# A change to a kernel

A Trainium2 kernel in Tile. Each change is traced through the code before it is run; then its result is given, and at the end why.

## The inputs

From the reference program:

~~~python
D_MODEL = 1024
BATCH = 1
SEQ = 2048
DEPTH = 2
DEC_BATCH = 1
DEC_SEQ = 64
PAST_LEN = 256
CHUNK = 64
HEAD_DIM = 64
N_HEADS_A = 16
N_KV_A = 2
WINDOW_A = 128
PAST_CHUNKS_A = WINDOW_A // CHUNK
N_HEADS_B = 16
PAST_CHUNKS_B = 8
REL_CLIP_B = 128
T5_BUCKETS = 32
T5_MAX_DIST = 128
WIDTH_A = N_HEADS_A * HEAD_DIM
WIDTH_B = N_HEADS_B * HEAD_DIM
IN_A = 2 * WIDTH_A + 2 * N_KV_A * HEAD_DIM
IN_B = 2 * WIDTH_B + 2 * N_HEADS_B * HEAD_DIM
EPS = 1e-6
NEG_INF = -1e30
kernel_name = 'hybrid_streaming_swa_sink_chunkband_step'
_drawn_inputs = setup_inputs
def setup_inputs(seed: int = 0) -> dict:
    key = jax.random.key(seed)
    ks = jax.random.split(key, 20)
    f32 = jnp.float32
    la = min(WINDOW_A, PAST_LEN)
    lb = min(PAST_CHUNKS_B * CHUNK, PAST_LEN)
    nrm = lambda k, shape, s=1.0: (jax.random.normal(k, shape, f32) * s).astype(f32)
    return {
        'x_prompt': nrm(ks[0], (BATCH, SEQ, D_MODEL)),
        'x_sample': nrm(ks[1], (DEC_BATCH, DEC_SEQ, D_MODEL)),
        'cache_k_a': nrm(ks[2], (DEC_BATCH, la, N_KV_A, HEAD_DIM)),
        'cache_v_a': nrm(ks[3], (DEC_BATCH, la, N_KV_A, HEAD_DIM)),
        'cache_k_b': nrm(ks[4], (DEC_BATCH, lb, N_HEADS_B, HEAD_DIM)),
        'cache_v_b': nrm(ks[5], (DEC_BATCH, lb, N_HEADS_B, HEAD_DIM)),
        't5_table': nrm(ks[6], (T5_BUCKETS, N_HEADS_A), 0.3),
        'norm_a': 1.0 + nrm(ks[7], (D_MODEL,), 0.02),
        'w_in_a': nrm(ks[8], (D_MODEL, IN_A), D_MODEL ** -0.5),
        'q_norm_a': 1.0 + nrm(ks[9], (HEAD_DIM,), 0.02),
        'k_norm_a': 1.0 + nrm(ks[10], (HEAD_DIM,), 0.02),
        'sinks_a': nrm(ks[11], (N_HEADS_A,), 0.5),
        'w_out_a': nrm(ks[12], (WIDTH_A, D_MODEL), WIDTH_A ** -0.5),
        'norm_b': 1.0 + nrm(ks[13], (D_MODEL,), 0.02),
        'w_in_b': nrm(ks[14], (D_MODEL, IN_B), D_MODEL ** -0.5),
        'q_norm_b': 1.0 + nrm(ks[15], (HEAD_DIM,), 0.02),
        'k_norm_b': 1.0 + nrm(ks[16], (HEAD_DIM,), 0.02),
        'rel_bias_b': nrm(ks[17], (N_HEADS_B, 2 * REL_CLIP_B + 1), 0.3),
        'w_out_b': nrm(ks[18], (WIDTH_B, D_MODEL), WIDTH_B ** -0.5),
    }
def setup_inputs(seed=0):
    import zlib
    import numpy as np
    out = dict(_drawn_inputs(seed))
    spreads = {}
    factors = {'t5_table': 2.804,
     'norm_a': 2.834,
     'q_norm_a': 8.0,
     'sinks_a': 64.0,
     'norm_b': 2.726,
     'q_norm_b': 8.0,
     'rel_bias_b': 4.377}
    for name, (base, spread) in spreads.items():
        noise = np.random.default_rng([zlib.crc32(name.encode()), seed]).standard_normal(out[name].shape)
        drawn = base * np.exp(spread * noise) if base else spread * noise
        out[name] = __import__('jax').numpy.asarray(drawn.astype(out[name].dtype))
    for name, factor in factors.items():
        out[name] = (out[name] * factor).astype(out[name].dtype)
    return out
~~~

## The kernel

This version passes the check below. Parts that the changes do not touch are left out, as marked.

~~~python
import math
from contextlib import ExitStack
import concourse.bass as bass
import concourse.tile as tile
from concourse import mybir
from concourse.masks import make_identity
from concourse._compat import with_exitstack
F32 = mybir.dt.float32
F32R = mybir.dt.float32r
AF = mybir.ActivationFunctionType
ALU = mybir.AluOpType
AX = mybir.AxisListType
P = 128
D = 1024
KC = 8
SEQ = 2048
TS = 64
TOK = SEQ + TS
UT = 256
NU = SEQ // UT
NT = SEQ // P
NO = 8
OT = TOK // NO
HD = 64
CA = 128
CB = 256
EPS = 1e-6
BIG = 1e30
VL = 383
WB = 3
XB = 4
XN = 6
EARLY = 3
MORE = 4.7
WN = 13
AVG_A = 5.02
AL, AP_ = 1.6, 2
BL, BP_ = 1.6, 4
FR = 0.6
LA = False
LB = True
PACE_B = 2.51
QY = 1
QS = 0
NS = 4
@with_exitstack
def hybrid_encoder_kernel(
    ctx: ExitStack,
    tc: tile.TileContext,
    x0: bass.AP,
    w_kv_a: bass.AP,
    w_qg_a: bass.AP,
    w_o_a: bass.AP,
    w_in_b: bass.AP,
    w_o_b: bass.AP,
    norms: bass.AP,
    qk_gain: bass.AP,
# ... lines 58 to 77 left out
):
    nc = tc.nc
    cp = ctx.enter_context(tc.tile_pool(name="cp", bufs=1))
    sb = ctx.enter_context(tc.tile_pool(name="sb", bufs=2))
    pp = ctx.enter_context(tc.tile_pool(name="pp", bufs=2, space=bass.MemoryType.PSUM))
    dr = ctx.enter_context(tc.tile_pool(name="dr", bufs=1, space=bass.MemoryType.DRAM))
    uid = [0]
    def const(shape, name, dt=F32):
        return cp.tile(shape, dt, tag=name, name=name)
    def t(tag, shape, bufs=2, dt=F32):
        uid[0] += 1
        return sb.tile(shape, dt, tag=tag, name=f"{tag}_{uid[0]}", bufs=bufs)
    def psum(tag, cols, bufs, pool=None):
        uid[0] += 1
        return (pool or pp).tile([P, cols], F32, tag=tag, name=f"{tag}_{uid[0]}", bufs=bufs)
# ... lines 93 to 105 left out
    qsc = const([P, 2], "qsc")
# ... lines 107 to 111 left out
    held = {}
    def constants():
        load(qkg, qk_gain)
        load(sink, sinks.partition_broadcast(P))
        load(tab[:32], t5_table)
        held["oh"] = oh = t("res", [P, 2 * OT], 2)
        load(oh[:32, :VL], t5_onehot)
        load(kgr, k_gain_row.partition_broadcast(P))
        nc.vector.tensor_scalar(qsc, qkg[:, 0:2], -1.0, 1.0, op0=ALU.mult, op1=ALU.mult)
        nc.vector.tensor_scalar(ksc, qkg[:, 2:4], HD ** 0.5, 1.0, op0=ALU.mult, op1=ALU.mult)
        nc.vector.tensor_scalar(nsink, sink, -1.0, 1.0, op0=ALU.mult, op1=ALU.mult)
        nc.vector.tensor_scalar(kgr, kgr, HD ** 0.5, 1.0, op0=ALU.mult, op1=ALU.mult)
    vec = dr.tile([2, 16, P, VL], F32, tag="vec", name="vec")
    def behind(x, anchor):
        tc.add_manual_dep(
            x, anchor.name,
            mybir.DependencyInfo(mybir.DependencyClass.NoSync, mybir.DependencyReason.DATA),
            reason="order",
        )
    def bias_vectors_a():
        oh = held["oh"]
        ps = psum("pj", 512, 2)
        nc.tensor.matmul(ps[:16, :VL], tab[:32, :16], oh[:32, :VL], start=True, stop=True)
        held["va"] = va = t("res", [P, 2 * OT], 2)
        nc.vector.tensor_scalar(va[:16, :VL], ps[:16, :VL], -1.0, 1.0, op0=ALU.mult, op1=ALU.mult)
    def bias_vectors_b():
        held["vb"] = vb = t("res", [P, 2 * OT], 2)
        vr = t("res", [P, 2 * OT], 2)
        load(vr[:16, :257], rel_rev)
        nc.vector.memset(vb[:16, 0:127], 0.0)
        nc.vector.tensor_scalar(
            vb[:16, 127:383], vr[:16, 0:256], vr[:16, 0:1], -1.0, op0=ALU.subtract, op1=ALU.mult
        )
    def spread(layer, q):
        v = held[("va", "vb")[layer]]
        h = slice(4 * q, 4 * q + 4)
        st = store(vec[layer, h], v[h, :VL].unsqueeze(1).to_broadcast([4, P, VL]))
        if layer or q:
            behind(st.ins, held["last"])
    BT = const([P, 3 * 640], "BT")
    def bias_tile(layer, head):
        if layer == 0:
            b = BT[:, 256 * (head % 7) : 256 * (head % 7) + 256]
            near = b
        else:
            b = BT[:, 640 * (head % 3) : 640 * (head % 3) + 640]
            near = b[:, 384:640]
            if head < 3:
                nc.gpsimd.memset(b[:, 0:384], 0.0)
        src = vec[layer, head, 0, 127:128]
        load(near, bass.AP(tensor=src.tensor, offset=src.offset, ap=[[VL - 1, P], [1, 256]]))
        nc.gpsimd.memset(near[0:64, 192:256], BIG)
        if layer == 0 or head < 3:
            nc.gpsimd.memset(b[64:128, 0:64], BIG)
        return b
    def copy_caches(i):
        dst, src, n = (
            (ka_s, ck_a_rows[0], 64), (va_s, ck_a_rows[1], 64),
            (kb_s, ck_b_rows[0], 192), (vb_s, ck_b_rows[1], 192),
        )[i]
        behind(store(dst[0:n, :], src[64 : 64 + n, :]).ins, held["last"])
    units = [(u, UT, [(2 * u, 0, P), (2 * u + 1, P, P)]) for u in range(NU)]
    units.append((NU, TS, [(NT, 0, TS)]))
    order = units[:-2] + [units[-1], units[-2]]
    og = [dr.tile([P, KC, TOK], F32, tag=n, name=n) for n in ("oga", "ogb")]
    x1 = dr.tile([P, KC, TOK], F32, tag="x1", name="x1")
    class Item:
        pass
    class Background:
        def __init__(self):
            self.queue, self.anchors, self.cost, self.lazy = [], {}, 0.0, LA
        def put(self, cost, fn, urgent=False):
            it = Item()
            it.fn, it.cost, it.urgent = fn, cost, urgent
            if urgent:
                self.queue.insert(sum(q.urgent for q in self.queue), it)
            else:
                self.queue.append(it)
            self.cost += cost
            if not self.lazy:
                self.run(it)
            return it
        def anchor(self, *instructions):
            for r in instructions:
                self.anchors[r.ins.engine] = r.ins
        def run(self, it):
            if it.fn is None:
                return
            fn, it.fn = it.fn, None
            self.queue.remove(it)
            self.cost -= it.cost
            traced = nc.cur_bb.bb.instructions
            start = len(traced)
            fn()
            for x in traced[start:]:
                a = self.anchors.get(x.engine)
                if a is not None and self.lazy:
                    tc.add_manual_dep(
                        x, a.name,
                        mybir.DependencyInfo(mybir.DependencyClass.NoSync, mybir.DependencyReason.DATA),
                        reason="background",
                    )
        def drain(self, budget):
            while self.queue and budget > 0:
                budget -= self.queue[0].cost
                self.run(self.queue[0])
        def share(self, least, parts):
            self.drain(max(least, self.cost / parts))
    bg = Background()
    def load_weights(g, *specs):
        chunks, raws = [], []
        for src, C in specs:
            J = 512 // C
            for c in range(KC // J):
                chunks.append((src[c // 2, :, J * (c % 2) : J * (c % 2 + 1), :], C, J, J * c))
        def fetch():
            if len(raws) < len(chunks):
                src, C, J, _ = chunks[len(raws)]
                raw = t("wraw", [P, 512], WB)
                rv = raw.rearrange("p (k c) -> p k c", k=J)
                load(rv, src)
                raws.append(rv)
        def split(i, w):
            def fn():
                _, C, J, k0 = chunks[i]
                rv = raws[i]
                w.h = wh = t("wh", [P, J, C], WN, F32R)
                w.l = wl = t("wl", [P, J, C], WN, F32R)
                if g is None:
                    nc.scalar.copy(wh, rv)
                    nc.vector.tensor_tensor(wl, rv, wh.bitcast(F32), op=ALU.subtract)
                else:
                    for j in range(J):
                        s = gain[:, g, k0 + j : k0 + j + 1]
                        nc.scalar.activation(wh[:, j, :], rv[:, j, :], AF.Identity, scale=s)
                        nc.vector.scalar_tensor_tensor(
                            wl[:, j, :], rv[:, j, :], s, wh[:, j, :].bitcast(F32),
                            op0=ALU.mult, op1=ALU.subtract,
                        )
                fetch()
            return fn
        ws, todo = [], []
        for i, (_, C, J, k0) in enumerate(chunks):
            if k0 == 0:
                ws.append([])
            w = Item()
            todo.append((i, w))
            for j in range(J):
                ws[-1].append((w, j))
        def emit(m=len(chunks)):
            while len(raws) < min(WB, len(chunks)):
                fetch()
            for _ in range(min(m, len(todo))):
                i, w = todo.pop(0)
                w.item = bg.put(0.66, split(i, w))
        return ws, fetch, emit
    def weights_of(w, k):
        wt, j = w[k]
        bg.run(wt.item)
        return wt.h[:, j, :], wt.l[:, j, :]
    def load_act(src, o, T, squares=False, joint=False, lead=None):
        x = Item()
        x.parts, x.items, x.squares, x.sum = [], [], [], []
        raws = []
        def fetch():
            c = len(raws)
            if c < 4:
                raw = t("xraw", [P, 2 * OT], XB)
                rv = raw[:, : 2 * T].rearrange("p (k s) -> p k s", k=2)
                held["last"] = load(rv, src[:, 2 * c : 2 * c + 2, o : o + T]).ins
                raws.append(rv)
        def split(c):
            def fn():
                if len(raws) <= c:
                    bg.run(x.squares[c - XB])
                rv = raws[c]
                if joint:
                    xh = t("xh", [P, 2, 2 * T], XN, F32R)
                    nc.scalar.copy(xh[:, :, :T], rv)
                    nc.gpsimd.tensor_tensor(xh[:, :, T:], rv, xh[:, :, :T].bitcast(F32), op=ALU.subtract)
                    x.parts.append((xh, None))
                else:
                    xh = t("xh", [P, 2, T], XN, F32R)
                    xl = t("xl", [P, 2, T], XN, F32R)
                    nc.scalar.copy(xh, rv)
                    nc.gpsimd.tensor_tensor(xl, rv, xh.bitcast(F32), op=ALU.subtract)
                    x.parts.append((xh, xl))
                if not squares:
                    fetch()
            return fn
        def square(c):
            def fn():
                s2 = t("res", [P, 2 * OT], 2)[:, : 2 * T].rearrange("p (k s) -> p k s", k=2)
                nc.scalar.activation(s2, raws[c], AF.Square)
                part = t("sqr", [P, 2 * T if joint else T], 2)
                nc.vector.tensor_tensor(part[:, :T], s2[:, 0], s2[:, 1], op=ALU.add)
                if x.sum:
                    nc.vector.tensor_tensor(x.sum[0][:, :T], x.sum[0][:, :T], part[:, :T], op=ALU.add)
                else:
                    x.sum.append(part)
                if joint and c == 3:
                    nc.vector.tensor_copy(x.sum[0][:, T:], x.sum[0][:, :T])
                fetch()
            return fn
        for _ in range(XB):
            fetch()
            if lead is not None:
                lead()
        for c in range(4):
            x.items.append(bg.put(0.52, split(c)))
            if squares:
                x.squares.append(bg.put(0.7, square(c)))
        return x
    rr = [const([P, NT + 1], f"rms{l}") for l in range(2)]
    def token_scales(layer, unit, x):
        for q, q2 in zip(x.items, x.squares):
            bg.run(q)
            bg.run(q2)
        part = x.sum[0]
        _, T, tiles = unit
        ps = psum("tp", 512, 1)
        for i, (tt, t0, n) in enumerate(tiles):
            nc.tensor.matmul(ps[:, 2 * i : 2 * i + 2], part[:, i * P : (i + 1) * P], ones, start=True, stop=True)
        v = t("ms", [P, 4])
        w = len(tiles)
        nc.vector.tensor_scalar(
            v[:, : 2 * w], ps[:, : 2 * w], 1.0 / D, EPS, op0=ALU.mult, op1=ALU.add
        )
        tt = tiles[0][0]
        nc.gpsimd.tensor_tensor(
            rr[layer][:, tt : tt + w],
            v[:, : 2 * w].rearrange("p (i e) -> p i e", e=2)[:, :, 0],
            mhalf[:, :w],
            op=ALU.pow,
        )
    def project(tile_, xc, w, C, res, ps=None):
        tt, t0, n = tile_
        ps = ps or psum("pj", 512, 2)
        for k in range(KC):
            wh, wl = weights_of(w, k)
            xh, xl = xc.parts[k // 2]
            if xl is None:
                if k == 0:
                    nc.tensor.matmul(ps[:, :C], xh[:, k % 2, :], wh, start=True, stop=False)
                nc.tensor.matmul(ps[:n, :C], xh[:, k % 2, :n], wl, start=False, stop=False)
                if k > 0:
                    nc.tensor.matmul(ps[:, :C], xh[:, k % 2, :], wh, start=False, stop=k == KC - 1)
                cost = 2 * C / 2400
            else:
                xh, xl = (a[:, k % 2, t0 : t0 + n] for a in (xh, xl))
                nc.tensor.matmul(ps[:n, :C], xh, wh, start=k == 0, stop=False)
                nc.tensor.matmul(ps[:n, :C], xh, wl, start=False, stop=False)
                nc.tensor.matmul(ps[:n, :C], xl, wh, start=False, stop=k == KC - 1)
                cost = 3 * C / 2400
            if k < KC - 1:
                yield cost
        res.append(ps)
        return cost
    def scaled(layer, tt, n, dst, ps):
        sc = rr[layer][:, tt : tt + 1]
        if n == P:
            nc.scalar.activation(dst, ps, AF.Identity, scale=sc)
        else:
            nc.scalar.activation(dst[:n], ps[n:], AF.Identity, scale=sc[n:])
            nc.vector.scalar_tensor_tensor(dst[:n], ps[:n], sc[:n], dst[:n], op0=ALU.mult, op1=ALU.add)
    def evacuate(layer, tt, n, ps, C, G, b=None):
        a = t("pa", [P, 384], 4)
        scaled(layer, tt, n, a[:, : C - G], ps[:, : C - G])
        if not G:
            return a
        if b is not None:
            scaled(layer, tt, n, b[:, :G], ps[:, C - G : C])
            return a
        b = t("pb", [P, 256], 5)
        scaled(layer, tt, n, b[:, :G], ps[:, C - G : C])
        return a, b
    def head_norm(n, src):
        H = src.shape[1] // HD
        f = []
        def squares():
            sq = t("sq", [P, 256], 2)
            f.append(t("f", [P, 4], 3))
            fv = f[0][:n, :H]
            for h in range(H):
                c = slice(h * HD, (h + 1) * HD)
                nc.vector.tensor_tensor_reduce(
                    out=sq[:n, c], in0=src[:, c], in1=src[:, c], op0=ALU.mult, op1=ALU.add,
                    scale=1.0, scalar=HD * EPS, accum_out=fv[:, h : h + 1],
                )
            nc.gpsimd.tensor_tensor(fv, fv, mhalf[:n, :H], op=ALU.pow)
        def scale():
            fv = f[0][:n, :H]
            sv = src.rearrange("p (h d) -> p h d", d=HD)
            nc.vector.tensor_tensor(sv, sv, fv.unsqueeze(2).to_broadcast([n, H, HD]), op=ALU.mult)
        return [bg.put(0.15 * H, squares, True), bg.put(0.1 * H, scale, True)]
    def gate(n, g):
        def fn():
            W = g.shape[1]
            e = t("sq", [P, 256], 2)
            nc.scalar.activation(e[:n, :W], g, AF.Tanh, scale=0.5)
            nc.vector.scalar_tensor_tensor(g, e[:n, :W], 1.0, g, op0=ALU.add, op1=ALU.mult)
        return [bg.put(0.3, fn)]
    def split_v(n, src, vt):
        sv = src.rearrange("p (h d) -> p h d", d=HD)
        nc.scalar.copy(vt[:n, :, 0:HD], sv)
        nc.gpsimd.tensor_tensor(vt[:n, :, HD:P], sv, vt[:n, :, 0:HD].bitcast(F32), op=ALU.subtract)
    def store_kv(layer, n, kn, v, kdst, vdst):
        def fn():
            ko = t("ko", [P, 2 * HD], 1)
            nc.gpsimd.tensor_tensor(ko[:n], kn, kgr[:n, layer, :], op=ALU.mult)
            store(kdst, ko[:n])
            store(vdst, v)
        return bg.put(0.1, fn)
    KA = const([P, SEQ], "KA", F32R)
    KB = const([P, SEQ], "KB", F32R)
    VT = const([P, NT, 2, P], "VT", F32R)
    KSA = const([P, CB + TS], "KSA", F32R)
    KSB = const([P, CB + TS], "KSB", F32R)
    VS = const([P, 3, 2, P], "VS", F32R)
    def split_to(dst_hi, dst_lo, src, scale=None):
        if scale is None:
            a = nc.scalar.copy(dst_hi, src)
            b = nc.vector.tensor_tensor(dst_lo, src, dst_hi.bitcast(F32), op=ALU.subtract)
        else:
            a = nc.scalar.activation(dst_hi, src, AF.Identity, scale=scale)
            b = nc.vector.scalar_tensor_tensor(
                dst_lo, src, scale, dst_hi.bitcast(F32), op0=ALU.mult, op1=ALU.subtract
            )
        return a, b
    def load_cache(ktsrc, vsrc, C, both):
# ... lines 442 to 444 left out
        if both:
            split_to(KSA[0:64, 0:C], KSA[64:128, 0:C], raw[0:64, :C])
            split_to(KSB[64:128, 0:C], KSB[0:64, 0:C], raw[64:128, :C])
        else:
            load(r2[0:64, :C], ktsrc[64:128, :])
            split_to(KSA[0:64, 0:C], KSA[64:128, 0:C], raw[0:64, :C])
            split_to(KSB[0:64, 0:C], KSB[64:128, 0:C], r2[0:64, :C])
        rvv = rv[:, : C].rearrange("p (c h d) -> p c h d", h=2, d=HD)
        load(rvv, vsrc)
        nt = C // P
        for c in range(nt):
            split_to(VS[:, c, :, 0:HD], VS[:, c, :, HD:P], rvv[:, c])
    def transpose(out, in_):
        n = in_.shape[0]
        nc.tensor.transpose(out, in_, ident[:n, :n])
    halves = [slice(0, 64), slice(64, 128)]
    class Filler:
        def __init__(self):
            self.jobs, self.n, self.gen, self.done, self.total = [], -1, None, 0.0, 0.0
            self.attending = False
        def add(self, prefetch, weights, gen, early=True):
            j = Item()
            j.prefetch, j.weights, j.gen, j.early = prefetch, weights, gen, early
            self.jobs.append(j)
        def step(self):
            if self.gen is None:
                self.n += 1
                if self.n >= len(self.jobs):
                    return False
                if self.n == 0:
                    self.x = self.jobs[0].prefetch()
                    self.jobs[0].weights()
                for q in self.x.items:
                    bg.run(q)
                if self.n + 1 < len(self.jobs):
                    nxt = self.jobs[self.n + 1]
                    self.x = nxt.prefetch()
                    if nxt.weights is not None:
                        nxt.weights()
                if self.n + EARLY < len(self.jobs):
                    nxt = self.jobs[self.n + EARLY]
                    if nxt.weights is not None and nxt.early:
                        nxt.weights(WN - 8)
                self.gen = self.jobs[self.n].gen()
# ... lines 489 to 492 left out
            self.done += c
            if not self.attending:
                bg.drain(FR * c)
            return True
        def to(self, mark):
            while self.done < mark - 0.01 and self.step():
                pass
    filler = Filler()
    finished = {}
    def layer_a():
# ... lines 503 to 505 left out
        def add_unit(qd, unit):
# ... lines 507 to 513 left out
            def prefetch():
                lead = None
                if qd == 0 and u == 0:
                    (st.wkv, st.w[0]), lead, st.emit[0] = load_weights(0, (w_kv_a, 256), (w_qg_a[0], 512))
                st.x[qd, u] = x = load_act(x0, u * UT, T, qd == 0, T == TS, lead)
                return x
            def weights(*m):
                if qd not in st.emit:
                    (st.w[qd],), _, st.emit[qd] = load_weights(0, (w_qg_a[qd], 512))
                st.emit[qd](*m)
                if qd == 0:
                    constants()
            def take_kv(it, ps):
                tt, t0, n = it.tile
                last = u == NU
                it.kv = pr = evacuate(0, tt, n, ps, 256, 0)
                kn, v = pr[:n, 0:128], pr[:n, 128:256]
                split_v(n, v, VS[:, 1] if last else VT[:, tt])
                it.todo = head_norm(n, kn)
                if last:
                    it.todo.append(store_kv(0, n, kn, v, ka_s[64:128, :], va_s[64:128, :]))
                elif tt == NT - 1:
                    it.todo.append(store_kv(0, n, kn, v, ka_p, va_p))
            def take_qg(it, ps):
                tt, t0, n = it.tile
                it.pr, it.gate = evacuate(0, tt, n, ps, 512, 256)
                it.todo += head_norm(n, it.pr[:n, 0:256]) + gate(n, it.gate[:n])
                it.ready = True
            def both(gens):
                left, c = list(gens), [0.0] * len(gens)
                while left:
                    for g in list(left):
                        try:
                            yield next(g)
                        except StopIteration as e:
                            c[left.index(g)] = e.value
                            left.remove(g)
                return c
# ... lines 552 to 567 left out
            def gen():
                xc = st.x.pop((qd, u))
                for it in mine:
# ... lines 571 to 580 left out
                    if it is mine[-1]:
                        if qd == 0 and 1 <= u <= 3:
                            spread(0, u)
                        if qd == 1 and u == 0:
                            bias_vectors_b()
                        if qd == 1 and 1 <= u <= 4:
                            spread(1, u - 1)
                        if qd == 2 and 1 <= u <= 4:
                            copy_caches(u - 1)
                    yield c
            for it in mine:
                filler.total += 8 * (2 if it.tile[2] < P else 3) * (512 if qd else 768) / 2400
                it.mark = filler.total
            if qd == 0 and u == 0:
                mine[0].mark = filler.total
            filler.add(prefetch, weights if u == 0 else None, first if qd == 0 and u == 0 else gen, qd > 1)
        for qd in range(4):
            for unit in order:
                add_unit(qd, unit)
        def keys(it, tp):
            tt, t0, n = it.tile
            gk = ksc[:, 0:1]
            if it.unit[0] == NU:
                kd = [a[:, CA : CA + TS] for a in (KSA, KSB)]
            else:
                kd = [a[:, tt * P : (tt + 1) * P] for a in (KA, KB)]
            for kk, rows in zip(kd, halves):
                nc.scalar.activation(kk[0:64], tp[rows], AF.Identity, scale=gk[rows])
            for kk, rows in zip(kd, halves):
                nc.vector.scalar_tensor_tensor(
                    kk[64:128], tp[rows], gk[rows], kk[0:64].bitcast(F32),
                    op0=ALU.mult, op1=ALU.subtract,
                )
        def queries(it):
            for q in it.todo:
                bg.run(q)
            n = it.tile[2]
            tp = psum("tp", 512, 1)
            if it.qd == 0:
                transpose(tp[:, 2 * n : 3 * n], it.kv[:n, 0:128])
            for j in range(2):
                transpose(tp[:, j * n : (j + 1) * n], it.pr[:n, j * P : (j + 1) * P])
            if it.qd == 0:
                keys(it, tp[:, 2 * n : 3 * n])
            it.q1 = q1 = t("q1", [P, 4, P], 2, F32R)
            it.q2 = q2 = t("q2", [64, 4, P], 2, F32R)
            d1 = [q1.rearrange("p (j e) s -> p j e s", e=2)[:, :, hh, :n] for hh in range(2)]
            d2 = [q2.rearrange("p (j e) s -> p j e s", e=2)[:, :, hh, :n] for hh in range(2)]
            src = [tp[r, : 2 * n].rearrange("p (j s) -> p j s", j=2) for r in halves]
            for hh, rows in enumerate(halves):
                nc.scalar.activation(d1[hh][rows], src[hh], AF.Identity, scale=qsc[rows, 0:1])
            def low(hh, rows):
                def fn():
                    nc.vector.scalar_tensor_tensor(
                        d2[hh], src[hh], qsc[rows, 0:1], d1[hh][rows].bitcast(F32),
                        op0=ALU.mult, op1=ALU.subtract,
                    )
                    nc.vector.tensor_copy(d1[hh][halves[1 - hh]], d1[hh][rows].bitcast(F32))
                return fn
            it.todo = []
            for hh, rows in enumerate(halves):
                low(hh, rows)()
        def scores(it):
            for q in it.todo:
                bg.run(q)
            qd = it.qd
            u = it.unit[0]
            tt, t0, n = it.tile
            if qd not in st.bias:
                st.bias[qd] = [bias_tile(0, 4 * qd + h) for h in range(4)]
                if qd == 0:
                    load_cache(ckt_a, cv_a, CA, False)
            bias = st.bias[qd]
            kv = qd // 2
            K = (KA, KB)[kv]
            if u == NU:
                K = (KSA, KSB)[kv]
                k0, nk, b0 = 0, CA + TS, 0
                it.vts = [(VS[:, 0, kv], P), (VS[:TS, 1, kv], TS)]
            elif tt == 0:
                k0, nk, b0 = 0, P, P
                it.vts = [(VT[:, 0, kv], P)]
            else:
                k0, nk, b0 = (tt - 1) * P, 2 * P, 0
                it.vts = [(VT[:, tt - 1, kv], P), (VT[:, tt, kv], P)]
            keys_ = K[:, k0 : k0 + nk]
            Sv = []
            for h in range(4):
                if h % 2 == 0:
                    S = psum_a("sa", 512, 4)
                    Sv += [S[:, 0:256], S[:, 256:512]]
                nc.tensor.matmul(Sv[h][:n, :nk], it.q1[:, h, :n], keys_, start=True, stop=False)
                nc.tensor.matmul(Sv[h][:n, :nk], it.q2[:, h, :n], keys_[0:64], start=False, stop=True)
            it.nm = nm = t("nm", [P, 4], 3)
            it.sm = sm = t("sm", [P, 4], 3)
            it.pe = []
            for j in range(2):
                p = t("p", [P, 640], 3)
                pv = p[:, :512].rearrange("p (h k) -> p h k", h=2)
                it.pe.append(pv)
                for h in (2 * j, 2 * j + 1):
                    mi = nc.vector.tensor_tensor_reduce(
                        out=pv[:n, h % 2, :nk], in0=Sv[h][:n, :nk], in1=bias[h][:n, b0 : b0 + nk],
                        op0=ALU.add, op1=ALU.min, scale=1.0,
                        scalar=nsink[:n, 4 * qd + h : 4 * qd + h + 1], accum_out=nm[:n, h : h + 1],
                    )
                for h in (2 * j, 2 * j + 1):
                    ex = nc.scalar.activation(
                        pv[:n, h % 2, :nk], pv[:n, h % 2, :nk], AF.Exp,
                        scale=-1.0, bias=nm[:n, h : h + 1], accum_out=sm[:n, h : h + 1],
                    )
            bg.anchor(mi, ex)
            es = t("es", [P, 4], 3)
            nc.gpsimd.tensor_tensor(es[:n], nm[:n], sink[:n, 4 * qd : 4 * qd + 4], op=ALU.add)
            nc.scalar.activation(es[:n], es[:n], AF.Exp)
            nc.gpsimd.tensor_tensor(sm[:n], sm[:n], es[:n], op=ALU.add)
            nc.vector.reciprocal(sm[:n], sm[:n])
            it.G = G = t("G", [P, 256])
            nc.gpsimd.tensor_tensor(
                G[:n].rearrange("p (h d) -> p h d", d=HD),
                it.gate[:n].rearrange("p (h d) -> p h d", d=HD),
# ... lines 702 to 704 left out
        def values(it):
            qd = it.qd
            tt, t0, n = it.tile
            ph = t("ph", [P, 6, 256], 2, F32R)
            pl = t("pl", [P, 6, 256], 2, F32R)
            hi, lo = [], []
            for c, (vt, kn) in enumerate(it.vts):
                PT = psum_a("sa", 512, 4)
# ... lines 713 to 715 left out
                lo.append(pl[:kn, 2 * c : 2 * c + 2, :].rearrange("p a b -> p (a b)")[:, : 4 * n])
                bg.anchor(*split_to(hi[c], lo[c], PT[:kn, : 4 * n]))
            it.hi, it.lo = hi, lo
            GT = psum("tp", 512, 1)
# ... lines 720 to 722 left out
        def outputs(it):
# ... lines 724 to 726 left out
            O = psum("o", 512, 1)
# ... lines 728 to 739 left out
        def pipeline():
            N = len(items)
            for i in range(-3, N + 1):
                c0 = filler.done
                end = c0 + 5.2
                if i + 3 < N:
                    end = max(items[i + 3].mark, c0 + AVG_A)
                filler.attending = i >= 0
                if 0 <= i < N:
                    scores(items[i])
                    bg.share(AL, AP_)
                filler.to(c0 + 0.3 * (end - c0))
                if 0 <= i - 1:
                    values(items[i - 1])
                    bg.share(AL, AP_)
                filler.to(c0 + 0.9 * (end - c0))
                if 0 <= i + 2 < N:
                    queries(items[i + 2])
                filler.to(c0 + 0.95 * (end - c0))
                if 0 <= i - 1:
                    outputs(items[i - 1])
                filler.to(end)
                assert i + 3 >= N or items[i + 3].ready
        return pipeline
    def gate_t(GT, n):
        J = GT.shape[1]
        gt = t("gt", [P, 256], 1)
        gtv = gt[:, : J * n].rearrange("p (j s) -> p j s", j=J)
        nc.scalar.activation(gtv, GT, AF.Identity, scale=0.5)
        return gtv
    def finish_pairs(Ov, gtv, n, dst):
        J = gtv.shape[1]
        o1 = t("o1", [P, 256])
        o1v = o1[:, : J * n].rearrange("p (j s) -> p j s", j=J)
        for hh, rows in enumerate(halves):
            nc.scalar.copy(o1v[rows], Ov[64:128, :, hh, :])
        for hh, rows in enumerate(halves):
            nc.vector.tensor_tensor(o1v[rows], Ov[0:64, :, hh, :], o1v[rows], op=ALU.add)
        nc.gpsimd.tensor_tensor(o1v, gtv, o1v, op=ALU.mult)
        store(dst, o1v)
    def layer_b():
# ... lines 781 to 783 left out
        def add_unit(hp, unit):
# ... lines 785 to 790 left out
            def prefetch():
                for j in range(NO):
                    assert finished["x1", j] == 2 or j * OT >= u * UT + T
                st.x[hp, u] = x = load_act(x1, u * UT, T, hp == 0, T == TS)
                return x
            def weights(*m):
                if hp not in st.emit:
                    (st.w[hp],), _, st.emit[hp] = load_weights(1, (w_in_b[hp], 512))
                st.emit[hp](*m)
            def gen():
                xc = st.x.pop((hp, u))
                it.prs, it.todo = [], []
                it.gate = t("pb", [P, 2, P], 5)
                for e, (tt, t0, n) in enumerate(tiles):
                    out = []
                    c = yield from project((tt, t0, n), xc, st.w[hp], 512, out)
                    if hp == 0 and e == 0:
                        token_scales(1, unit, xc)
                    pr = evacuate(1, tt, n, out[0], 512, P, it.gate[:, e])
                    it.prs.append(pr)
                    v, kn = pr[:n, 256:384], pr[:n, 128:256]
                    split_v(n, v, VS[:, 2] if last else VT[:, tt])
                    it.todo += head_norm(n, pr[:n, 0:256]) + gate(n, it.gate[:n, e])
                    if last:
# ... lines 815 to 819 left out
                    yield c
            filler.total += 8 * (6 if T == UT else 2) * 512 / 2400
            it.mark = filler.total
            filler.add(prefetch, weights if u == 0 else None, gen)
        for hp in range(8):
            for unit in order:
                add_unit(hp, unit)
        def queries(it):
            for q in it.todo:
                bg.run(q)
            u, T, tiles = it.unit
            gk = ksc[:, 1:2]
            if u == 1:
                load_cache(ckt_b[it.hp], cv_b[it.hp], CB, True)
            tp = psum("tp", 512, 1)
            for pr, (tt, t0, n) in zip(it.prs, tiles):
                for j in range(2):
                    transpose(tp[:, j * T + t0 : j * T + t0 + n], pr[:n, j * P : (j + 1) * P])
            it.q1 = q1 = t("q1", [P, 2, UT], 2, F32R)
            it.q2 = q2 = t("q2", [P, UT], 2, F32R)
            if u == NU:
                kd = [a[:, CB : CB + TS] for a in (KSA, KSB)]
            else:
                kd = [a[:, u * UT : (u + 1) * UT] for a in (KA, KB)]
            qt = [tp[r, 0:T] for r in halves]
            kt = [tp[r, T : 2 * T] for r in halves]
            for hh, rows in enumerate(halves):
                nc.scalar.activation(q1[rows, hh, :T], qt[hh], AF.Identity, scale=qsc[rows, 1:2])
                nc.scalar.activation(kd[hh][rows], kt[hh], AF.Identity, scale=gk[rows])
            def low(hh, rows):
                def fn():
                    nc.vector.scalar_tensor_tensor(
                        q2[rows, :T], qt[hh], qsc[rows, 1:2], q1[rows, hh, :T].bitcast(F32),
                        op0=ALU.mult, op1=ALU.subtract,
                    )
                    nc.vector.scalar_tensor_tensor(
                        kd[hh][halves[1 - hh]], kt[hh], gk[rows], kd[hh][rows].bitcast(F32),
                        op0=ALU.mult, op1=ALU.subtract,
                    )
                    nc.vector.tensor_copy(q1[halves[1 - hh], hh, :T], q1[rows, hh, :T].bitcast(F32))
                return fn
            it.todo = [bg.put(1.0, low(hh, rows), True) for hh, rows in enumerate(halves)]
        def scores(it, i, h):
            u, T, tiles = it.unit
            hp = it.hp
            if hp not in st.bias:
                st.bias[hp] = [bias_tile(1, 2 * hp + e) for e in range(2)]
            bias = st.bias[hp][h]
            last = u == NU
            tt, t0, n = tiles[i]
            if i == 0 and h == 0:
                for q in it.todo:
                    bg.run(q)
                it.sm = t("sm", [P, 4], 3)
                it.nm = t("nm", [P, 4], 3)
                it.p, it.ph, it.pl = {}, {}, {}
                it.base = 0 if last else max(tt - 4, 0)
            if last:
                K, k0, nk = (KSA, KSB)[h], 0, CB + TS
                near, b0 = P, 256
            else:
                kt0 = max(tt - 4, 0)
                K, k0, nk = (KA, KB)[h], kt0 * P, (tt - kt0 + 1) * P
                near, b0 = max(nk - 256, 0), 640 - nk
            S = psum_b("sb", 1024, 2)
            rows = halves[h]
            o = 512 - near
            for c0, c1 in ((0, near), (near, nk)):
                if c0 == c1:
                    continue
                kk = K[:, k0 + c0 : k0 + c1]
                dst = S[:n, o + c0 : o + c1]
                nc.tensor.matmul(dst, it.q1[:, h, t0 : t0 + n], kk, start=True, stop=False)
                nc.tensor.matmul(dst, it.q2[rows, t0 : t0 + n], kk[rows], start=False, stop=True)
            nmh = it.nm[:n, 2 * i + h : 2 * i + h + 1]
            it.p[i, h] = p = t("p", [P, 640], 3)
            mi = nc.vector.tensor_tensor_reduce(
                out=p[:n, :nk], in0=S[:n, o : o + nk], in1=bias[:n, b0 : b0 + nk],
                op0=ALU.add, op1=ALU.min, scale=1.0, scalar=3e38, accum_out=nmh,
            )
            ex = nc.scalar.activation(
                p[:n, :nk], p[:n, :nk], AF.Exp,
                scale=-1.0, bias=nmh, accum_out=it.sm[:n, 2 * i + h : 2 * i + h + 1],
            )
            bg.anchor(mi, ex)
            if i == len(tiles) - 1 and h == 1:
                w = 2 * len(tiles)
                nc.vector.reciprocal(it.sm[:n, :w], it.sm[:n, :w])
                it.G = G = t("G", [P, 256])
                for e in range(len(tiles)):
                    nc.gpsimd.tensor_tensor(
                        G[:n, e * P : (e + 1) * P].rearrange("p (h d) -> p h d", d=HD),
                        it.gate[:n, e].rearrange("p (h d) -> p h d", d=HD),
# ... lines 913 to 915 left out
        def values(it, i, h):
            u, T, tiles = it.unit
            last = u == NU
            tt, t0, n = tiles[i]
            if i == 0:
                it.ph[h] = t("ph", [P, 6, 256], 2, F32R)
                it.pl[h] = t("pl", [P, 6, 256], 2, F32R)
            if last:
                sizes, kb = [P, P, TS], 0
            else:
                kt0 = max(tt - 4, 0)
                sizes, kb = [P] * (tt - kt0 + 1), kt0 - it.base
            PT = psum_b("sb", 1024, 2)
# ... lines 929 to 935 left out
            for c, m, kn in groups:
                bg.anchor(*split_to(
                    it.ph[h][:kn, kb + c : kb + c + m, t0 : t0 + n],
                    it.pl[h][:kn, kb + c : kb + c + m, t0 : t0 + n],
                    PTv[:kn, c : c + m, :n],
                ))
            it.sizes = sizes
        def outputs(it, h):
# ... lines 944 to 947 left out
            if h == 0:
                it.O = psum("o", 512, 1)
            else:
                GT = psum("tp", 512, 1)
                for e, (_, t0, _) in enumerate(tiles):
                    transpose(GT[:, t0 : t0 + n], it.G[:n, e * P : (e + 1) * P])
                gt = gate_t(GT[:, :T].rearrange("p (j s) -> p j s", j=1), T)
            mm = []
            if last:
                for c, kn in enumerate(sizes):
                    mm.append((VS[:kn, c, h], c, kn, 0, TS))
            else:
                ta, tb = tiles[0][0], tiles[1][0]
                for kt in range(max(tb - 4, 0), ta + 1):
                    mm.append((VT[:, kt, h], kt - it.base, P, 0, UT))
                if ta >= 4:
                    mm.append((VT[:, ta - 4, h], ta - 4 - it.base, P, 0, P))
                mm.append((VT[:, tb, h], tb - it.base, P, P, UT))
            for x, (vt, c, kn, q0, q1_) in enumerate(mm):
                dst = it.O[:, h * T + q0 : h * T + q1_]
                nc.tensor.matmul(dst, vt, it.ph[h][:kn, c, q0:q1_], start=x == 0, stop=False)
                nc.tensor.matmul(dst, vt, it.pl[h][:kn, c, q0:q1_], start=False, stop=x == len(mm) - 1)
            if h == 1:
                finish_pairs(
                    it.O[:, : 2 * T].rearrange("p (j e s) -> p j e s", j=1, e=2),
                    gt,
                    T,
                    og[1][:, it.hp : it.hp + 1, u * UT : u * UT + T],
                )
                finished[1, u] = finished.get((1, u), 0) + 1
        def pipeline():
            filler.attending = False
            bg.lazy = LB
            filler.to(its[1].mark - 5.12)
            queries(its[0])
            filler.to(its[1].mark)
            filler.attending = True
            prev = pend = None
            for x, it in enumerate(its):
                heads = [(i, h) for h in range(2) for i in range(len(it.unit[2]))]
                c0 = filler.done
                end, near = c0 + PACE_B * len(heads), 1e9
                if x + 2 < len(its):
                    near = its[x + 2].mark
                    if len(its[x + 1].unit[2]) + len(its[x + 2].unit[2]) < 4:
                        near += MORE
                    end = max(its[x + 2].mark, min(end, its[x + 3].mark - 1.0 if x + 3 < len(its) else end))
                def goal(s):
                    filler.to(c0 + min((end - c0) * s / (2 * len(heads)), (near - c0) * s / NS))
                for y, (i, h) in enumerate(heads):
                    scores(it, i, h)
                    bg.share(BL, BP_)
                    goal(2 * y + 1)
                    nxt = None
                    if prev is not None:
                        values(*prev)
                        bg.share(BL, BP_)
                        if prev[1] == len(prev[0].unit[2]) - 1:
                            nxt = prev[0], prev[2]
                    prev = it, i, h
                    if pend is not None:
                        outputs(*pend)
                    pend = nxt
                    goal(2 * y + 2)
                    if y == (QY if len(heads) == 4 else QS) and x + 1 < len(its):
                        queries(its[x + 1])
                        near = 1e9
                assert x + 2 >= len(its) or its[x + 2].ready
            values(*prev)
            filler.to(filler.done + 2.6)
            if pend is not None:
                outputs(*pend)
            filler.to(filler.done + 2.6)
            outputs(prev[0], prev[2])
        return pipeline
    def output_jobs(layer, half, xin, xout):
        st = Item()
        st.x, st.emit = {}, None
        def weights(*m):
            if st.emit is None:
                (st.w,), _, st.emit = load_weights(None, ((w_o_a, w_o_b)[layer][half], 512))
            st.emit(*m)
        def add_unit(j):
            o = j * OT
            def prefetch():
                for u, T, tiles in units:
                    if u * UT < o + OT and u * UT + T > o:
                        assert finished[layer, u] == (4 * len(tiles), 8)[layer]
                st.x[j] = x = load_act(og[layer], o, OT)
                return x
# ... lines 1038 to 1066 left out
    with tc.manual_schedule(engines={mybir.EngineType.PE}):
# ... lines 1068 to 1073 left out
        with tc.tile_pool(name="pa", bufs=4, space=bass.MemoryType.PSUM) as scores_pool[0]:
            attend_a()
        with tc.tile_pool(name="pb", bufs=2, space=bass.MemoryType.PSUM) as scores_pool[0]:
            attend_b()
        filler.attending = False
        filler.to(filler.total)
_OUTS = [
# ... lines 1081 to 1090 left out
def _t5_onehot():
    import numpy as np
    rel = np.arange(VL) - 255
    n = np.abs(rel)
    lim = [12, 16, 23, 32, 46, 64, 91]
    large = 8 + np.sum(n[:, None] >= np.array(lim)[None, :], axis=1)
    b = np.where(rel > 0, 16, 0) + np.where(n < 8, n, large)
    oh = np.zeros((32, VL), np.float32)
    oh[b, np.arange(VL)] = 1.0
    return oh
def kernel(**inputs):
# ... lines 1102 to 1107 left out
    def kblocks(w):
        n = w.shape[1]
        return w.reshape(4, 2, P, n).transpose(0, 2, 1, 3)
# ... lines 1111 to 1164 left out
    for name, arr in ins.items():
        arr = np.ascontiguousarray(arr)
        arrays[f"in_{name}_dram"] = arr
        args.append(
            nc.dram_tensor(f"in_{name}_dram", arr.shape, _mybir.dt.from_np(arr.dtype), kind="ExternalInput").ap()
        )
    for i, shape in enumerate(_OUTS):
        args.append(nc.dram_tensor(f"out_{i}_dram", shape, _mybir.dt.float32, kind="ExternalOutput").ap())
# ... lines 1173 to 1181 left out
~~~

## The check

Each version is built for the chip and then run in the instruction-level simulator with its race detector on. The run must end, and the outputs must be finite and agree with the reference within bounds. A version can fail by a data race, a semaphore race, a deadlock, NaN or inf, wrong values, a read of memory that it has not written, or a refusal by the build. The simulator fills memory that was never written with NaN and refuses most reads of bytes that still belong to an earlier tile. Tile gives a tile its slot at its first write; tiles of one tag take their slots in the order in which the code first writes them, while other ready work may be reordered; a deadlock over slots is found when the kernel is built.

## Change 1, to the kernel above

~~~diff
--- before.py
+++ after.py
@@ -37,9 +37,10 @@
 AL, AP_ = 1.6, 2
 BL, BP_ = 1.6, 4
 FR = 0.6
-LA = False
+LA = True
 LB = True
-PACE_B = 2.51
+PACE_B = 2.45
+PACE_S = 2.9
 QY = 1
 QS = 0
 NS = 4
@@ -329,7 +330,7 @@
             bg.run(q2)
         part = x.sum[0]
         _, T, tiles = unit
-        ps = psum("tp", 512, 1)
+        ps = psum("tp", 512, 1) if layer == 0 else psum("pj", 512, 2)
         for i, (tt, t0, n) in enumerate(tiles):
             nc.tensor.matmul(ps[:, 2 * i : 2 * i + 2], part[:, i * P : (i + 1) * P], ones, start=True, stop=True)
         v = t("ms", [P, 4])
@@ -986,7 +987,7 @@
             for x, it in enumerate(its):
                 heads = [(i, h) for h in range(2) for i in range(len(it.unit[2]))]
                 c0 = filler.done
-                end, near = c0 + PACE_B * len(heads), 1e9
+                end, near = c0 + (PACE_B if len(heads) == 4 else PACE_S) * len(heads), 1e9
                 if x + 2 < len(its):
                     near = its[x + 2].mark
                     if len(its[x + 1].unit[2]) + len(its[x + 2].unit[2]) < 4:
~~~

### Trace

1. The diff, in order.
 - `LA = True`: `Background.lazy` starts true, so layer A's `bg.put` queues work. Tags whose first writes move: `wh`/`wl` (13), `wraw` (3, from the fourth chunk on), `xh`/`xl` (6), `res` (2), `sqr` (2), `sq` (2), `f` (3), `ko` (1).
 - `PACE_B` 2.51 to 2.45, plus a new `PACE_S = 2.9`: filler budget per head.
 - `token_scales`: layer 1 takes its PSUM tile from `pj` (2 banks) instead of `tp` (1 bank).
 - `end`: four-head units use `PACE_B`, two-head units `PACE_S`.

2. Can a consumer be traced before its deferred producer? `weights_of` does `bg.run(wt.item)` before reading `wt.h`; `step` runs every `self.x.items`; `token_scales` runs items and squares; layer A's `queries` runs `it.todo`, which holds norms, gates and `store_kv`. `run` clears `it.fn`, so a second call returns. Each consumer forces its own item.

3. Does deferring change the order within `it.todo`? Urgent items are inserted after the existing urgent ones, so `squares` precedes `scale` for kv, then for pr. `store_kv` is not urgent and follows `scale` in both drain and `todo`. `ko` therefore reads normalised `kn`.

4. Activation slots. `load_act` fetches all four chunks (`XB` = 4), so `len(raws) <= c` never holds. At job 0 the x1 loads are traced before x0's squares; those loads wait for the four `xraw` releases. The squares need only loaded data, one `res` slot beside `oh`, and `sqr`. `token_scales` of unit 0 forces any square not drained. The cycle does not form. In unit 3, `va` still holds one `res` slot and squares use the other. `vb` and `vr` come in qd 1, after qd 0's squares.

5. Weight slots, first job. `lead` fetches chunks 0 to 3 into three `wraw` slots; the fourth load waits for split 0. Each split then fetches one more. Runs in order 0, 1, 2, ... release slots in order.
 What if kv and qg are interleaved through `both`? Then split 4 would be traced after split 0 and before split 1; raw 4 would need a slot from raw 1 to 3, while `wh` of chunk 1 would be written after `wh` of chunk 4: a cycle. The body of `first` is left out. The printed `mine[0].mark = filler.total` says both tiles of unit 0 finish together, which suits pairing tiles, but the order is not printed. This stays open.

6. Later weights. For qd 1, eight splits queue while twelve qd 0 pairs live; thirteen slots leave one free, and the rest wait for the last qd 0 matmuls, which do not need them. For qd 2, `weights(WN - 8)` puts 5: 8 + 5 = 13. FIFO order and ascending k agree.

7. Do the new NoSync edges close a cycle? Each goes from a queued instruction, drained or forced, to an earlier-traced `mi`, `ex` or `split_to` on its engine. Those need `p`, `ph`, `pl`, `nm`, `sm` and score banks, none released by layer A's queued work. No cycle is seen.

8. `token_scales` in `pj`, layer 1. The projection of tile 0 holds one bank; the scale matmul takes the other once the previous tile is evacuated. `evacuate` needs `rr`, which needs only `part` and this bank. Tile 1's projection then takes a released bank. Sums go to columns 0 to 3 with `start=True, stop=True`. The Trainium skill says such a start clears a whole bank's bits over the written quadrants, but no open group shares this bank. `nc.vector` reads it into SBUF `v`; Pool reads `v` and `mhalf`.

9. Pace. Two heads: 5.02 becomes 5.8; four heads: 10.04 becomes 9.8. `max(its[x + 2].mark, ...)` keeps the ready assertion, and the `its[x + 3].mark - 1.0` cap bounds run-ahead. At the end of an iteration `pa` then holds at most two tiles of x+2 and one finished tile of x+3, under 4; `pb` holds at most four gates, under 5. At the tail, u = 8 then u = 7 add about 15.6 of filler instead of 15.06. At 264 tokens and 512 outputs a job costs near 10.6, so job 6, the first reading unit 7, is prefetched around 53. The output assertion has room.

10. Layer-0 output jobs: their body is left out, but `bg.lazy = LB` is already set before most of them run in layer B, so they were already exercised lazily.

11. Weighing. Deferred reads are forced, new banks are free of overlap, and pacing keeps its bounds. The riskiest new access is a deferred `wh` write read by a matmul, closed by `bg.run(wt.item)`. The remaining risk is the slot cycle of step 5, only if the unseen `first` mixes kv and qg. A pass is expected.

Verdict before the run: it passes the check (chance of passing: 72 in 100).

### Result

The version deadlocked.

~~~text
DeadlockException: Deadlock detected!
Tile wraw_646_2820 (needed by I-2821, InstDMACopy from kernel.py::233) is waiting for a slot of tag 'wraw' of pool 'sb' (bufs=3); all of that tag's slots are held by wraw_617_2720, wraw_618_2722, wraw_619_2724.
Tile xraw_615_2716 (needed by I-2717, InstDMACopy from kernel.py::282) is waiting for a slot of tag 'xraw' of pool 'sb' (bufs=4); all of that tag's slots are held by xraw_567_2536, xraw_568_2538, xraw_613_2712, xraw_614_2714.
Tile p_602_2679 (needed by I-2680, InstCustomDveAnt from kernel.py::683) is waiting for a slot of tag 'p' of pool 'sb' (bufs=3); all of that tag's slots are held by p_558_2504, p_559_2509, p_601_2674.
If the tiles on a line above must be live at the same time, raise bufs= for their tag or give some of them another tag.
  line 1174, in kernel: with _tile.TileContext(nc, schedule_with_timeline_sim=True) as tc:
~~~

## Trying a fix

`p_602` waits for `p_558`, which is released only by PE transposes in `values(items[i - 1])`, after `scores(items[i])`. Layer A needs four `p` tiles there and has three. PE keeps program order, so filler matmuls between the two calls come first. Their deferred inputs (`split`, `square`, norms) now get edges from `Background.run` to the last `mi` and `ex`, which need `p_602`. That is the cycle set off by `LA = True`. `xraw_615` is likely waiting for such deferred readers of `xraw_567` and `xraw_568`; `wraw_646` waits behind unread chunks. A repair must anchor to work that needs no later PE work. The first pair writes `p_601` in the third slot, so anchoring there needs no extra SBUF. Layer B holds two `p` tiles and the anchors in `values` claim free slots.

~~~diff
--- before.py
+++ after.py
@@ -691,5 +691,6 @@
                         scale=-1.0, bias=nm[:n, h : h + 1], accum_out=sm[:n, h : h + 1],
                     )
-            bg.anchor(mi, ex)
+                if j == 0:
+                    bg.anchor(mi, ex)
             es = t("es", [P, 4], 3)
             nc.gpsimd.tensor_tensor(es[:n], nm[:n], sink[:n, 4 * qd : 4 * qd + 4], op=ALU.add)
~~~

The first pair's `mi` and `ex` need only a `p` slot freed by the previous `values` call, so queued work can feed the filler matmuls before PE reaches the transposes that free `p_558`. No tile or data dependency changes, and SBUF use stays as it was. The remaining risk is another slot cycle in a left-out body or at the start of qd 1, or the new pace in layer B, which this build never reached. Chance of passing: 77 in 100.

The patched version passed the check.

The pass confirms that the first pair's `mi` and `ex` are safe anchors; the patched version was not run on a chip. The patch cures the fault and gives up only holding queued work behind the second pair. The cause's "must anchor" is too strong: a fourth `p` slot would also break the circle, if SBUF has room. Its "norms" feed the transposes in `queries`, issued after `values`, not filler matmuls. That PE transposes in `values` are what release `p_558` rests on lines 713 to 715, which are left out; the message shows only which tiles hold the slots.

## Why change 1 failed

The deciding rule comes from the code and the message: a slot is granted only after its holder's last reader has been scheduled, and PE follows program order under `tc.manual_schedule(engines={mybir.EngineType.PE})`. An ordering edge to an instruction therefore takes over that instruction's wait for a slot. With `LA = False`, `run` added no edge in layer A, since it adds them only under `self.lazy`; three `p` slots were then enough.

On a chip. The build stops while the instructions are being ordered, so no program exists and nothing reaches a chip.

The trace in hindsight. Step 7 went wrong. It listed `p` among the needs of `mi` and `ex`, then said these are "none released by layer A's queued work". It looked at direct readers and not at what stands ahead of them on PE.

Counting would have pointed to it: two tiles of the previous item and two of the current one make four, against three slots, before `values(items[i - 1])` is issued. That count alone is harmless, since the kernel before the change has it too and passes. The edge in `run` makes it matter.

Step 2 checked that each consumer forces its producer, which settles tracing order but not when the producer may run. Step 4 tested the `xraw` slots at job 0, before any `scores` has set an anchor; its list of what the squares need leaves out the anchor that later jobs add.

Step 11 was wrong to leave the cycle of step 5 as the only remaining risk, an error that follows from step 7. The patched version does not touch the first job and passes, so the slot cycle left open in step 5 does not form. The new pace and the `pj` bank of steps 8 and 9 are unchanged in it too, and brought no failure.

To carry over. When deferred work is given an ordering edge to another instruction, list the slots that instruction waits for and follow their release through any stream kept in program order, here PE, checking whether instructions that need the deferred work stand ahead of the releasing reader.
